# A change to a kernel

A Trainium2 kernel in raw Bass. Each change is traced through the code before it is run; then its result is given, and at the end why.

## The inputs

From the reference program:

~~~python
D_MODEL = 2048
BATCH = 1
SEQ = 256
DEPTH = 2
CHUNK = 64
RET_WIDTH = D_MODEL // 2
RET_HEADS = 4
RET_HEAD_DIM = RET_WIDTH // RET_HEADS
ROPE_BASE = 10000.0
RET_GN_EPS = 1e-5
RWKV_WIDTH = D_MODEL - RET_WIDTH
RWKV_HEAD_DIM = 64
RWKV_HEADS = RWKV_WIDTH // RWKV_HEAD_DIM
RWKV_LN_EPS = 64e-5
DECAY_RANK = _rwkv_lora_rank(1.8, 0.5)
ICLR_RANK = _rwkv_lora_rank(1.8, 0.5)
VRES_RANK = _rwkv_lora_rank(1.3, 0.5)
GATE_RANK = _rwkv_lora_rank(0.6, 0.8)
RET_IN = 4 * RET_WIDTH
RWKV_IN = 3 * RWKV_WIDTH + DECAY_RANK + ICLR_RANK + GATE_RANK
EVEN_IN = RET_IN + RWKV_IN
LRU_WIDTH = D_MODEL
LRU_BLOCK = 256
LRU_BLOCKS = LRU_WIDTH // LRU_BLOCK
CONV_WIDTH = 4
LRU_C = 8.0
D_FF = 4 * D_MODEL
NORM_EPS = 1e-6
N_EVEN = (DEPTH + 1) // 2
N_ODD = DEPTH // 2
kernel_name = 'hybrid_retention_rwkv7_rglru_trunk'
~~~

The reference program's inputs, by name, type and shape:

~~~text
x: float32 [1, 256, 2048]
ev_norm: float32 [1, 2048]
ev_w_in: float32 [1, 2048, 7456]
ev_w_out: float32 [1, 2048, 2048]
rw_mu: float32 [1, 3360]
rw_w0: float32 [1, 1024]
rw_w2: float32 [1, 64, 1024]
rw_a0: float32 [1, 1024]
rw_a2: float32 [1, 64, 1024]
rw_g2: float32 [1, 160, 1024]
rw_k_k: float32 [1, 1024]
rw_k_a: float32 [1, 1024]
rw_r_k: float32 [1, 16, 64]
rw_lnx_w: float32 [1, 1024]
rw_lnx_b: float32 [1, 1024]
rw_v0: float32 [0, 1024]
rw_v1: float32 [0, 1024, 32]
rw_v2: float32 [0, 32, 1024]
od_norm: float32 [1, 2048]
od_w_in: float32 [1, 2048, 4096]
od_conv_w: float32 [1, 4, 2048]
od_conv_b: float32 [1, 2048]
od_gx_w: float32 [1, 8, 256, 256]
od_gx_b: float32 [1, 2048]
od_ga_w: float32 [1, 8, 256, 256]
od_ga_b: float32 [1, 2048]
od_lam: float32 [1, 2048]
od_w_out: float32 [1, 2048, 2048]
ff_norm: float32 [2, 2048]
ff_w1: float32 [2, 2048, 8192]
ff_w2: float32 [2, 8192, 2048]
final_norm: float32 [2048]
~~~

## The kernel

This version passes the check below. Parts that the changes do not touch are left out, as marked.

~~~python
from contextlib import ExitStack
import concourse.bass as bass
from concourse import mybir
ALU = mybir.AluOpType
ACT = mybir.ActivationFunctionType
AX_X = mybir.AxisListType.X
F32 = mybir.dt.float32
F32R = mybir.dt.float32r
P = 128
T = 256
HALVES = T // P
D = 2048
KT = D // P
WIDE = 512
# ... lines 15 to 42 left out
def trunk(nc, x_in, params, consts, cossin, rdecay, ev_w_in, ev_w_out, rw_w2, rw_a2, rw_g2, od_w_in, gx_w, ga_w,
          od_w_out, ff_w1, ff_w2, final_norm, out):
    ctx = ExitStack()
    with ctx:
# ... lines 47 to 49 left out
        def sem(name):
            if name not in sems:
                sems[name] = ctx.enter_context(nc.semaphore(name))
            return sems[name]
# ... lines 54 to 69 left out
        x = lasting("x", [P, HALVES, D])
# ... lines 71 to 77 left out
        ssq = lasting("ssq", [P, 4, HALVES])
        rstd = lasting("rstd", [P, HALVES])
        lam = lasting("lam", [P, 6, KT])
        stg = lasting("stg", [P, 2, HALVES, WIDE])
        junk = lasting("junk", [P, WIDE])
# ... lines 83 to 90 left out
        ret_tok = early("ret_tok", [P, 8, HALVES, WIDE])
# ... lines 92 to 110 left out
        table_d = rt("table_d", [P, RET_HEADS, HALVES, T])
        scores = rt("scores", [P, 2, HALVES, T])
        rstat, rmean, rdev = (rw("rstat", [P, HALVES, 6]), rw("rmean", [P, RET_HEADS, HALVES, 2]),
                              rw("rdev", [P, RET_HEADS, HALVES]))
# ... lines 115 to 133 left out
        hi_ready, lo_ready, unit_used = sem("hi_ready"), sem("lo_ready"), sem("unit_used")
        t_done = [sem("t_done0"), sem("t_done1")]
        x_landed = [sem(f"x_landed{k}") for k in range(4)]
        x_updated, ssq_done = sem("x_updated"), sem("ssq_done")
# ... lines 138 to 140 left out
        def wait_count(eng, s, value):
            if not isinstance(value, int) or value > 0:
                eng.wait_ge(s, value)
# ... lines 144 to 147 left out
        def split_hi(act, n, j, wide=WIDE):
            act.wait_ge(raw_landed[j % RING], 16 * (2 * n + j // RING + 1))
            wait_count(act, unit_used, 8 * n + j - RING + 1)
            act.activation(w_hi[:, j % RING, :, 0:wide], raw[:, j % RING, :, 0:wide], ACT.Copy).then_inc(hi_ready, 1)
        def split_lo(dve, n, j, wide=WIDE):
            dve.wait_ge(hi_ready, 8 * n + j + 1)
            dve.tensor_tensor(w_lo[:, j % RING, :, 0:wide], raw[:, j % RING, :, 0:wide],
                              w_hi[:, j % RING, :, 0:wide], ALU.subtract).then_inc(lo_ready, 1)
        def multiply_part(pe, n, part, lhs, bank, wide=WIDE):
# ... lines 157 to 167 left out
        def multiply_unit(pe, n, j, lhs, bank, wide=WIDE):
            for part in range(4 * j, 4 * j + 4):
                multiply_part(pe, n, part, lhs, bank, wide)
        def sp_group(sp, g, w, row0, col0, side=None):
            for j in range(UNITS):
                row = row0 + (D // 2 if j < UNITS // 2 else -(D // 2)) if g.get("swap") else row0
                load_unit(sp, g["n"], j, w, row, col0, g["wide"])
                if side:
                    side("sp", sp, j)
        def pe_group(pe, g, lhs, prev=None, side=None):
            if g["free"]:
                pe.wait_ge(*g["free"])
            for j in range(UNITS):
                if j == 2 and prev:
                    pe_post(pe, prev)
                if callable(g["need"]):
                    g["need"](pe, j)
                elif g["need"] is not None and j in (0, 6):
                    pe.wait_ge(lhs_ready, g["need"][j // 6])
                multiply_unit(pe, g["n"], j, lhs, g["bank"], g["wide"])
                if side:
                    side("pe", pe, j)
        def act_group(act, g, prev=None, side=None):
            for j in range(UNITS):
                split_hi(act, g["n"], j, g["wide"])
                if j == 2 and prev:
                    act_evacuate(act, prev)
                if j == 5 and prev:
                    act_after_transpose(act, prev)
                if side:
                    side("act", act, j)
        def dve_group(dve, g, prev=None, side=None):
            for j in range(UNITS):
                split_lo(dve, g["n"], j, g["wide"])
                if j == 2 and prev:
                    dve_evacuate(dve, prev)
                if j == 5 and prev:
                    dve_after_transpose(dve, prev)
                if j == 7 and prev:
                    dve_finish_norm(dve, prev)
                if side:
                    side("dve", dve, j)
        def act_evacuate(act, g):
            if g["post"] in ("square", "z"):
                act.wait_ge(unit_used, 8 * (g["n"] + 1))
                act.wait_ge(rstd_ready, g["norm"])
                wait_count(act, t_done[g["bank"]], g["tused"])
                for h in range(HALVES):
                    last = act.activation(stg[:, g["bank"], h, 0:g["wide"]], acc[2 * g["bank"] + h][:, 0:g["wide"]],
                                          g.get("func", ACT.Relu if g["post"] == "square" else ACT.Copy),
                                          scale=rstd[:, h:h + 1])
                    last.then_inc(stg_written, 1)
        def pool_square(pool, g):
            pool.wait_ge(stg_written, 2 * g["stg"] + 2)
            s = stg[:, g["bank"], :, :]
            pool.tensor_tensor(s, s, s, ALU.mult).then_inc(squared, 1)
        def pe_post(pe, g):
            b = g["bank"]
            if g["post"] == "x":
                if not g["transposed"]:
                    return
                if g.get("loaded"):
                    pe.wait_ge(x_landed[g["col"] // WIDE], 16)
                else:
                    pe.wait_ge(x_updated, g["xu"] + 1)
                src = lambda h, c: x[:, h, g["col"] + c * P:g["col"] + (c + 1) * P]
            else:
                if g["post"] == "square":
                    pe.wait_ge(squared, g["hid"] + 1)
                else:
                    pe.wait_ge(stg_written, 2 * g["stg"] + 2)
                src = lambda h, c: stg[:, b, h, c * P:min((c + 1) * P, g["wide"])]
            if g["tp"]:
                pe.wait_ge(*g["tp"])
            for c in range(-(-g["wide"] // P)):
                for h in range(HALVES):
                    s = src(h, c)
# ... lines 245 to 267 stand in the diff
            if g["post"] == "square":
                act.wait_ge(t_done[b], g["tused"] + 1)
                for c in range(2):
                    t = (hidA_hi if g["g"] < 2 else hidB_hi)[:, (4 * g["g"] + 2 * c) % 8:(4 * g["g"] + 2 * c) % 8 + 2, :]
                    act.activation(t, tp[2 * b + c][:, :].rearrange("p (c t) -> p c t", c=2), ACT.Copy).then_inc(t_hi, 1)
        def dve_evacuate(dve, g):
            if g["post"] == "x" and not g.get("loaded"):
                dve.wait_ge(unit_used, 8 * (g["n"] + 1))
                for h in range(HALVES):
                    xs = x[:, h, g["col"]:g["col"] + WIDE]
                    last = dve.tensor_tensor(xs, acc[2 * g["bank"] + h][:, :], xs, ALU.add)
                last.then_inc(x_updated, 1)
        def dve_after_transpose(dve, g):
            b = g["bank"]
            if g["post"] == "x":
                if g["transposed"]:
                    for c in range(4):
                        kt = g["col"] // P + c
                        dve.wait_ge(t_hi, g["thi"] + 2 * (c // 2) + 2)
                        last = dve.scalar_tensor_tensor(xT_lo[:, kt, :], tp[2 * b + c // 2][:, (c % 2) * T:(c % 2 + 1) * T],
                                                        pcol(g["gain"], kt), xT_hi[:, kt, :], ALU.mult, ALU.subtract)
                        last.then_inc(lhs_ready, 1)
                if g["col"] == 3 * WIDE and g.get("summed", True):
                    dve.wait_ge(ssq_done, HALVES * (g["xs"] + 1))
                    dve.tensor_reduce(rstd[:, :], ssq[:, :, :].rearrange("p g h -> p h g"), AX_X, ALU.add).then_inc(var_ready, 1)
                    dve.wait_ge(var_ready, 2 * g["norm"] - 1)
                    dve.tensor_scalar(rstd[:, :], rstd[:, :], 1.0 / D, NORM_EPS, ALU.mult, ALU.add).then_inc(var_ready, 1)
            if g["post"] == "square":
                for c in range(2):
                    k = (4 * g["g"] + 2 * c) % 8
                    a, l = (hidA_hi, hidA_lo) if g["g"] < 2 else (hidB_hi, hidB_lo)
                    dve.wait_ge(t_hi, g["thi"] + c + 1)
                    dve.tensor_tensor(l[:, k:k + 2, :], tp[2 * b + c][:, :].rearrange("p (c t) -> p c t", c=2),
                                      a[:, k:k + 2, :], ALU.subtract).then_inc(lhs_ready, 1)
            if g["post"] == "z":
                for c in range(-(-g["wide"] // (2 * P))):
                    dve.wait_ge(t_done[b], g["tused"] + 1)
                    g["move"](dve, c, tp[2 * b + c]).then_inc(z_ready, 1)
        def dve_finish_norm(dve, g):
            if g["post"] == "x" and g["col"] == 3 * WIDE and g.get("summed", True):
                dve.wait_ge(std_ready, g["norm"])
                dve.reciprocal(rstd[:, :], rstd[:, :]).then_inc(rstd_ready, 1)
        def step(role, eng, g, w, row0, col0, lhs, prev, side=None):
            if role == "sp":
                sp_group(eng, g, w, row0, col0, side)
            elif role == "pe":
                pe_group(eng, g, lhs, prev, side)
            elif role == "act":
                act_group(eng, g, prev, side)
            elif role == "dve":
                dve_group(eng, g, prev, side)
            elif prev and prev["post"] == "square":
                pool_square(eng, prev)
        def finish(role, eng, prev):
            if role == "pe":
                pe_post(eng, prev)
            elif role == "act":
                act_evacuate(eng, prev)
                act_after_transpose(eng, prev)
            elif role == "dve":
                dve_evacuate(eng, prev)
                dve_after_transpose(eng, prev)
                dve_finish_norm(eng, prev)
            elif role == "pool" and prev["post"] == "square":
                pool_square(eng, prev)
        def load_posts(gain):
            return [dict(post="x", loaded=True, transposed=True, gain=gain, col=k * WIDE, bank=k % 2, wide=WIDE,
                         tused=k // 2, tp=(lhs_ready, 4 * (k - 1)) if k > 1 else None, xu=0, xs=k, thi=4 * k,
                         lhs=4 * k, norm=1) for k in range(4)]
        def residual(c, k, gain, q=0, last=True):
            return dict(n=c["n"] + k, bank=k % 2, post="x", col=k * WIDE, transposed=last and gain is not None, gain=gain,
                        summed=last, wide=WIDE, tused=c["tused"][k % 2] + k // 2, xu=c["xu"] + k, xs=c["xs"] + k,
                        thi=c["thi"] + 4 * k, lhs=c["lhs"] + 4 * k, tp=(lhs_ready, c["lhs"] + 4 * max(k - 1, 0)),
                        norm=c["norm"] + 1)
        def mlp_group(c, q, g, gain):
            n, lhs0 = c["n"] + 8 * q, c["lhs"] + 8 * q
            if g < 4:
                free = (x_updated, c["xu"] + 4 * (q - 1) + g + 3) if g < 2 else (stg_written, 2 * (c["stg"] + 4 * q + g - 1))
                return dict(n=n + g, bank=g % 2, post="square", g=g, wide=WIDE, free=free, need=(c["lhs"] - 4, c["lhs"]),
# ... lines 347 to 350 left out
            at = dict(n=n + 4, tused=[t + 2 * q + 2 for t in c["tused"]], xu=c["xu"] + 4 * q, xs=c["xs"], thi=c["thi"] + 8 * q + 8,
                      lhs=lhs0 + 8, norm=c["norm"])
            r = residual(at, k, gain, last=last)
            r["free"] = (stg_written, 2 * (c["stg"] + 4 * q + g - 1)) if k < 2 else (x_updated, at["xu"] + k - 1)
# ... lines 355 to 371 left out
        def after_mlp(c, gain):
            t = 4 if gain else 0
            return dict(n=c["n"] + 32, tused=[v + 8 + t // 2 for v in c["tused"]], stg=c["stg"] + 16, hid=c["hid"] + 16,
                        xu=c["xu"] + 16, xs=c["xs"] + 4, thi=c["thi"] + 32 + 4 * t, lhs=c["lhs"] + 32 + 4 * t,
# ... lines 376 to 380 left out
        rho_t, em_t = junk[:, 0:T], junk[:, T:2 * T]
# ... lines 382 to 386 left out
        LORA = dict(n=0, bank=0, post="z", wide=LORA_W, free=None, need=(12, 16), tused=2, stg=0, norm=1,
                    tp=(lhs_ready, 16), move=lora_move)
        def rkv(i, odd):
# ... lines 390 to 392 left out
            return dict(n=1 + v, bank=1 - odd, post="z", wide=WIDE, need=None, stg=1 + v, norm=1, move=move,
# ... lines 394 to 396 left out
        RET_N, RET_STG = 7, 7
        def once(eng, name, count):
            eng.wait_ge(sem(name), count)
# ... lines 400 to 414 left out
        def over_chunks(col, wide=P):
            return con[:, col:col + wide].rearrange("p (o n) -> p o n", o=1).broadcast_to((P, NCHUNK, wide))
# ... lines 417 to 483 left out
        def dve_front_sum(dve, q, bank=acc[0]):
            dve.wait_ge(sem("kk_sum_done"), q + 1)
            dve.tensor_scalar(nrm_t, bank[:, 0:T], 1e-24, None, ALU.max).then_inc(sem("kk_sum_read"), 1)
# ... lines 487 to 506 left out
        def act_front_square(act, q):
            act.wait_ge(sem("mixed"), 3 * q + 3)
            act.activation(b_t, z_at(q, K_BLOCK), ACT.Square, scale=pcol_at("k_k", q)).then_inc(sem("kk_square"), 1)
        def act_front_tanh(act, q, bank=acc[1]):
# ... lines 511 to 519 left out
        def act_front_root(act, q):
            act.wait_ge(sem("kk_sum_read"), q + 1)
# ... lines 522 to 528 left out
        def pe_front_lora(pe, q, bank=acc[1]):
# ... lines 530 to 534 left out
        def pe_front_sum(pe, q, bank=acc[0]):
# ... lines 536 to 538 left out
            mm(bank[:, 0:T], ones, b_t).then_inc(sem("kk_sum_done"), 1)
        def pe_mean(pe, n, bank=acc[0]):
# ... lines 541 to 543 left out
        def pe_variance(pe, n, bank=acc[0]):
# ... lines 545 to 549 left out
        def dve_centre(dve, n, bank=acc[0]):
            dve.wait_ge(sem("mean_done"), n + 1)
            dve.scalar_tensor_tensor(cen_t, bank[:, 0:T], -1.0 / CHUNK, out_t, ALU.mult, ALU.add).then_inc(sem("centred"), 1)
        def act_centre_square(act, n):
            act.wait_ge(sem("centred"), n + 1)
            act.activation(csq_t, cen_t, ACT.Square).then_inc(sem("centred_square"), 1)
        def dve_variance(dve, n, bank=acc[0]):
# ... lines 557 to 570 left out
        def dve_gate(dve, own, n, bank=acc[0]):
# ... lines 572 to 599 left out
        def rwkv_dve(dve, p, norm, front):
            g, q = RET_N + p, p + 1
# ... lines 602 to 623 left out
            split_lo(dve, g, 2)
            split_lo(dve, g, 3)
            for l in range(1, LEVELS):
# ... lines 627 to 633 left out
                if l == 2:
                    split_lo(dve, g, 4)
# ... lines 636 to 643 left out
                if l == 4:
                    split_lo(dve, g, 5)
# ... lines 646 to 652 left out
            split_lo(dve, g, 6)
            if norm:
                dve_result_lo(dve, p - 1)
            for c in range(NCHUNK - 1):
# ... lines 657 to 669 left out
                if c == 0:
                    split_lo(dve, g, 7)
                if c == 1 and front:
                    dve_front_kk(dve, front_own, q)
            if front:
                dve.wait_ge(sem("inv_t_done"), LEVELS * (p + 1))
                dve_front_keys(dve, q)
                split_lo(dve, g + 1, 0)
# ... lines 678 to 681 left out
                split_lo(dve, g + 1, 1)
            own.end()
        def rwkv_act(act, p, norm, front):
            g, q = RET_N + p, p + 1
# ... lines 686 to 689 left out
            split_hi(act, g, 2)
            split_hi(act, g, 3)
# ... lines 692 to 699 left out
            for l in range(LEVELS):
# ... lines 701 to 705 left out
                if l == 1:
                    split_hi(act, g, 4)
                    if front:
                        act_front_tanh(act, q)
                if l == 2:
                    split_hi(act, g, 5)
                if l == 3:
                    if norm:
                        act_result_hi(act, p - 1)
                    split_hi(act, g, 6)
# ... lines 716 to 718 left out
            for c in range(NCHUNK):
# ... lines 720 to 723 left out
                if c == 0:
                    split_hi(act, g, 7)
                    if front:
                        act_front_root(act, q)
                if front:
# ... lines 729 to 731 left out
                    if c == 2:
                        split_hi(act, g + 1, 0)
# ... lines 734 to 736 left out
            for h in range(HALVES):
                act.activation(ret_tok[:, bass.ds(p, 1), h, :].rearrange("p o n -> p (o n)"), acc[2 + h][:, :], ACT.Copy,
                               scale=rstd[:, h:h + 1]).then_inc(stg_written, 1)
            if front:
                split_hi(act, g + 1, 1)
        def more(pe, p, parts, m):
            due = min(32, parts[0] + m)
            for part in range(parts[1], due):
                multiply_part(pe, RET_N + p, part, xT, 1)
            parts[:] = due, max(due, parts[1])
        def rwkv_pe(pe, p, norm, front, parts):
# ... lines 748 to 766 left out
            last.then_inc(sem("tokens_done"), 1)
            if norm:
                pe_variance(pe, p - 1)
            more(pe, p, parts, 2)
            pe.wait_ge(sem("seen_ready"), 3 * p + 3)
            for c in range(NCHUNK):
                last = nc.tensor.transpose(tp[3][:, c * P:(c + 1) * P], beta_bd[:, c, :], ident)
            last.then_inc(sem("tokens_done"), 1)
            more(pe, p, parts, 2)
            pe.wait_ge(sem("inv_start"), p + 1)
            for c in range(NCHUNK):
                last = nc.tensor.transpose(tp[1][:, c * P:(c + 1) * P], key_bd[:, c, :], ident)
            last.then_inc(sem("inv_t_done"), 1)
            if front:
                pe_front_lora(pe, p + 1)
            pe.wait_ge(sem("tokens_ready"), 3 * p + 2)
            for l in range(1, LEVELS):
                more(pe, p, parts, 1)
                pe.wait_ge(sem("level_ready"), 5 * p + l)
                pe.wait_ge(sem("inv_t_ready"), LEVELS * p + l)
                for c in range(NCHUNK):
                    last = mm(tp[2][:, c * P:(c + 1) * P], level_a[:, c, :], inv_t[:, c, :])
                last.then_inc(sem("y_done"), 1)
                more(pe, p, parts, 2)
                pe.wait_ge(sem("w_ready"), 5 * p + l)
                if l > 1:
                    pe.wait_ge(sem("inv_ready"), 4 * p + l - 1)
                for c in range(NCHUNK):
                    last = mm(tp[1][:, c * P:(c + 1) * P], key_bd[:, c, :], beta_bd[:, c, :])
                last.then_inc(sem("inv_t_done"), 1)
                if l < LEVELS - 1:
                    for c in range(NCHUNK):
                        last = mm(tp[0][:, c * P:(c + 1) * P], beta_bd[:, c, :], key_bd[:, c, :])
                    last.then_inc(sem("inv_done"), 1)
                if l == 3 and front:
                    pe_front_sum(pe, p + 1)
            pe.wait_ge(sem("tokens_ready"), 3 * p + 3)
            for c in range(NCHUNK):
                s, v = state[:, c % 2, :], v_tok[:, c, :]
                if c:
                    pe.wait_ge(sem("state_ready"), 3 * p + c)
                    mm(tp[2][:, 0:P], kappa_bd[:, c, :], s, last=False)
                mm(tp[2][:, 0:P], seen_v[:, c, :], v, first=(c == 0)).then_inc(sem("rhs_done"), 1)
                if c == 0:
                    if front:
                        pe.wait_ge(sem("kk_sum_read"), p + 2)
                    else:
                        pe.wait_ge(sem("gated"), p)
                    mm(acc[0][:, 0:T], ones, sq_t).then_inc(sem("bonus_done"), 1)
                more(pe, p, parts, 1)
                if c == 0:
                    pe.wait_ge(sem("inv_t_ready"), LEVELS * (p + 1))
                pe.wait_ge(sem("rhs_ready"), NCHUNK * p + c + 1)
                mm(tp[3][:, 0:P], inv_t[:, c, :], rhs_u[:, :]).then_inc(sem("u_done"), 1)
                more(pe, p, parts, 1)
                pe.wait_ge(sem("u_ready"), NCHUNK * p + c + 1)
                if c < NCHUNK - 1:
                    mm(tp[0][:, 0:P], key_tok[:, c, :], v, last=False)
                    mm(tp[0][:, 0:P], beta_tok[:, c, :], u_bd[:, :], first=False).then_inc(sem("state_done"), 1)
                y = tp[1][:, c * CHUNK:(c + 1) * CHUNK]
                if c:
                    mm(y, s, chunks(rho_t)[:, c, :], last=False)
                mm(y, v, seen_y[:, 1, c, :], first=(c == 0), last=False)
                last = mm(y, u_bd[:, :], seen_y[:, 0, c, :], first=False)
            last.then_inc(sem("out_done"), 1)
            more(pe, p, parts, 32)
        def first_front(role, eng, j):
            if role == "dve":
                if j == 0:
                    once(eng, "masks_landed", 16)
                    rwkv_prepare_dve(eng)
                if j == 5:
# ... lines 839 to 844 stand in the diff
                    dve_front_key(eng, own, 0)
                    dve_front_kk(eng, own, 0)
            elif role == "act":
                if j == 3:
                    rwkv_prepare_act(eng)
                if j == 6:
# ... lines 851 to 856 stand in the diff
            elif role == "pe":
                if j == 6:
                    once(eng, "masks_landed", 16)
                    once(eng, "lora_inputs", 4)
                    eng.wait_ge(stg_written, 12)
                    pe_front_sum(eng, 0, acc[2])
                    pe_front_lora(eng, 0, acc[3])
        def even_in(role, eng, prev, parts):
            step(role, eng, LORA, ev_w_in, 0, RET_IN + 3 * RET_W, xT, prev)
            if role == "sp":
                eng.dma_start(con[:, P:], consts[:, P:]).then_inc(sem("masks_landed"), 16)
            step(role, eng, rkv(0, 0), ev_w_in, 0, RET_IN, xT, LORA)
            with eng.Fori(0, 2) as i:
# ... lines 870 to 881 stand in the diff
            if role == "pe":
                more(eng, 0, parts, 4)
        def rwkv(role, eng, parts):
            LAST = RW_BLOCKS - 1
            if role == "sp":
                with eng.Fori(0, RW_BLOCKS) as p:
                    for j in range(UNITS):
                        load_unit(eng, RET_N + p, j, ev_w_in, 0, p * WIDE)
            elif role == "pool":
                once(eng, "rw_zeroed", 11)
                once(eng, "masks_landed", 16)
                load_front_lora(eng, 0)
                load_gate_lora(eng, 0)
                once(eng, "lora_done", 1)
                load_front_lora(eng, 1)
                rwkv_pool(eng, 0, False, True)
                with eng.Fori(1, 4) as p:
                    rwkv_pool(eng, p, True, True)
                load_cos_sin(eng)
                for p in range(4, RW_BLOCKS):
                    rwkv_pool(eng, p, True, p < LAST - 1, turns=2 * (p - 4))
            elif role == "dve":
                once(eng, "z_ready", 14)
                dve_front_keys(eng, 0)
                dve_front_kappa(eng, 0)
                dve_front_rho(eng, 0)
                rwkv_dve(eng, 0, False, True)
                with eng.Fori(1, LAST) as p:
                    rwkv_dve(eng, p, True, True)
                rwkv_dve(eng, LAST, True, False)
            elif role == "act":
                rwkv_act(eng, 0, False, True)
                with eng.Fori(1, LAST) as p:
                    rwkv_act(eng, p, True, True)
                rwkv_act(eng, LAST, True, False)
            elif role == "pe":
                parts[0] = 0
                once(eng, "z_ready", 14)
                rwkv_pe(eng, 0, False, True, parts)
                with eng.Fori(1, LAST) as p:
                    rwkv_pe(eng, p, True, True, [0, 0])
                rwkv_pe(eng, LAST, True, False, [0, 0])
        def ret_view(kind, h, half=None, part=None):
            group, c0 = 2 * kind + h // 2, (h % 2) * 2 * P + (part or 0) * P
            c1 = c0 + (2 * P if part is None else P)
            return ret_tok[:, group, :, c0:c1] if half is None else ret_tok[:, group, half, c0:c1]
        ret_cos, ret_sin = z[:, V_BLOCK:V_BLOCK + 2, 0:P], z[:, V_BLOCK:V_BLOCK + 2, P:2 * P]
        rot_a, rot_b = (z[:, V_BLOCK + i, :].rearrange("p (h n) -> p h n", h=HALVES) for i in (2, 3))
        def load_cos_sin(pool):
            once(pool, "bonus_ready", 2)
            pool.dma_start(z[:, V_BLOCK:V_BLOCK + 2, :], cossin.rearrange("(h p) a c -> p h (a c)", p=P))\
                .then_inc(sem("cs_landed"), 16)
        def rotate_step(pool, item, i):
            t1, t2 = (ret_view(item % 2, item // 2, part=part) for part in range(2))
            products, rotated = sem("rotation_products"), sem("rotated")
            if item == 0 and i == 0:
                once(pool, "bonus_ready", 4)
                once(pool, "stg_written", 2 * (RET_STG + 4))
                once(pool, "cs_landed", 16)
            if i == 0 and item:
                pool.wait_ge(rotated, 2 * item)
            if i in (2, 3):
                pool.wait_ge(products, 4 * item + i - 1)
            if i == 4:
                pool.wait_ge(products, 4 * item + 4)
            out, a, b, op = ((rot_a, t1, ret_sin, ALU.mult), (rot_b, t2, ret_sin, ALU.mult), (t1, t1, ret_cos, ALU.mult),
                             (t2, t2, ret_cos, ALU.mult), (t1, t1, rot_b, ALU.subtract), (t2, t2, rot_a, ALU.add))[i]
            pool.tensor_tensor(out, a, b, op).then_inc(products if i < 4 else rotated, 1)
        RET_DONE = 2 * (RET_STG + 8)
        LAST = RW_BLOCKS - 1
        QK_BANKS = ((2, 3), (0, 1), (2, 3), (0, 1))
        OUT_BANKS = (tp[2], tp[3], tp[0], tp[1])
# ... lines 954 to 957 left out
        def retention(role, eng, g, w):
# ... lines 959 to 961 left out
            elif role == "pool":
# ... lines 963 to 970 left out
            elif role == "dve":
                def mask(h):
# ... lines 973 to 976 left out
                    eng.tensor_tensor(scores[:, h % 2, :, :], SCORE_BANKS[h][:, :].rearrange("p (m n) -> p m n", m=HALVES),
                                      table_d[:, h, :, :], ALU.mult).then_inc(sem("scores_ready"), 1)
                def stats(h):
                    once(eng, "ret_out_done", h + 1)
                    for i in range(HALVES):
                        eng.bn_stats(rstat[:, i, :], OUT_BANKS[h][:, i * T:(i + 1) * T]).then_inc(sem("ret_stats"), 1)
                    once(eng, "ret_stats", 4 * h + 2)
                    for i in range(HALVES):
# ... lines 985 to 989 left out
                def norm(a):
# ... lines 991 to 993 left out
                    for h in (2 * a, 2 * a + 1):
                        for i in range(HALVES):
# ... lines 996 to 999 left out
                for j in range(2):
                    split_lo(eng, n, j)
                mask(0)
                dve_variance(eng, LAST, acc[2])
                split_lo(eng, n, 2)
# ... lines 1005 to 1008 left out
                split_lo(eng, n, 3)
# ... lines 1010 to 1015 left out
                split_lo(eng, n, 4)
# ... lines 1017 to 1019 left out
                split_lo(eng, n, 5)
                norm(1)
                split_lo(eng, n, 6)
# ... lines 1023 to 1026 left out
                split_lo(eng, n, 7)
            elif role == "act":
# ... lines 1029 to 1037 left out
                split_hi(eng, n, 0)
                split_hi(eng, n, 1)
# ... lines 1040 to 1042 left out
                split_hi(eng, n, 2)
                split_hi(eng, n, 3)
# ... lines 1045 to 1048 left out
                split_hi(eng, n, 4)
                for a in range(2):
# ... lines 1051 to 1053 left out
                    split_hi(eng, n, 5 + a)
# ... lines 1055 to 1058 left out
                split_hi(eng, n, 7)
            elif role == "pe":
                def turn(bank, view, name):
                    for part in range(2):
                        for half in range(HALVES):
# ... lines 1064 to 1070 left out
                def score(h):
                    once(eng, "qk_ready", 2 * h + 2)
                    for m in range(HALVES):
# ... lines 1074 to 1077 left out
                def weigh(h):
                    once(eng, "scores_ready", h + 1)
                    for i in range(HALVES):
# ... lines 1081 to 1119 left out
                weigh(3)
                project(16)
                for h in range(RET_HEADS):
                    once(eng, "y_gated", h + 1)
                    turn(Y_BANKS[h], lambda half, part: y_ret(h, half)[:, part * P:(part + 1) * P], "y_turned")
                for j in range(4, UNITS):
                    once(eng, "ret_split", j - 3)
                    multiply_unit(eng, n, j, mixed, 0)
        C_EVEN_OUT = dict(n=15, tused=(6, 5), xu=0, xs=4, thi=16, lhs=16, norm=1)
        def mixed(kt):
            return hid((kt + KT // 2) % KT)
        def even_out_group(k):
            return dict(residual(C_EVEN_OUT, k, "ff_norm0"), swap=True, need=None,
                        free=None if k < 2 else (x_updated, C_EVEN_OUT["xu"] + k - 1))
        def even_projection(role, eng):
            retention(role, eng, even_out_group(0), ev_w_out)
            for k in range(1, 4):
                step(role, eng, even_out_group(k), ev_w_out, 0, k * WIDE, mixed, even_out_group(k - 1))
            return even_out_group(3)
        def out_projection(role, eng, c, w, gain, free, tp_first, need, prev=None, side=None):
            def g(k):
                r = residual(c, k, gain)
                r["free"] = free(k) if k < 2 else (x_updated, c["xu"] + k - 1)
                r["need"] = need if k == 0 else None
                if k < 2 and tp_first:
                    r["tp"] = tp_first
                return r
            for k in range(4):
                step(role, eng, g(k), w, 0, k * WIDE, hid, prev, side if k == 0 else None)
                prev = g(k)
            return prev
        C_MLP0 = dict(n=19, tused=(8, 7), stg=15, hid=0, xu=4, xs=8, thi=32, lhs=32, norm=2)
        C_ODD = after_mlp(C_MLP0, "od_norm")
        ODD_STG, ODD_Z = C_ODD["stg"], 14
        def branch(v):
            k = v % 4
            def move(dve, c, bank):
                return dve.tensor_copy(x_raw[:, 4 * k + 2 * c:4 * k + 2 * c + 2, CONV - 1:],
                                       bank[:, :].rearrange("p (c t) -> p c t", c=2))
            if v < 2:
                free, tp_free = (x_updated, C_ODD["xu"] - 1 + v), (lhs_ready, C_ODD["lhs"])
            else:
                free, tp_free = (stg_written, 2 * (ODD_STG + v - 1)), (z_ready, ODD_Z + 2 * (v - 1))
            if 3 <= v <= 6:
                tp_free = (sem("gates_read"), 8 * (v - 2))
            if 4 <= v <= 7:
                free = (sem("gates_read"), 8 * (v - 3))
            return dict(n=C_ODD["n"] + v, bank=v % 2, post="z", wide=WIDE, free=free, tp=tp_free, move=move,
                        need=(C_ODD["lhs"] - 4, C_ODD["lhs"]) if v == 0 else None, stg=ODD_STG + v, norm=C_ODD["norm"],
                        tused=C_ODD["tused"][v % 2] + v // 2, func=ACT.Gelu_apprx_tanh if v >= 4 else ACT.Copy)
        def branch_step(role, eng, v, prev):
            step(role, eng, branch(v), od_w_in, 0, (D if v < 4 else 0) + (v % 4) * WIDE, xT, prev,
                 odd_side(v) if v >= 2 else None)
        def prepare_lambda(role, eng):
            src = par[:, COLS["lam"][0]:COLS["lam"][0] + KT]
            a, e, zz, z2, q, out8 = (lam[:, i, :] for i in range(6))
            if role == "dve":
                own = Own(eng, "lambda_own")
                own(eng.tensor_scalar(zz, src, -1.0, None, ALU.mult))
                own(eng.tensor_tensor(a, src, zz, ALU.max))
                own(eng.tensor_scalar(out8, zz, 0.0, None, ALU.max))
                once(eng, "lambda_exp", 1)
                own(eng.tensor_scalar(q, e, 2.0, None, ALU.add))
                own(eng.reciprocal(q, q))
                own(eng.tensor_tensor(zz, e, q, ALU.mult))
                own(eng.tensor_tensor(z2, zz, zz, ALU.mult))
                own(eng.tensor_scalar(q, z2, 1.0 / 15, None, ALU.mult))
                for odd in (13, 11, 9, 7, 5, 3):
                    own(eng.scalar_tensor_tensor(q, q, 1.0 / odd, z2, ALU.add, ALU.mult))
                own(eng.scalar_tensor_tensor(q, q, 1.0, zz, ALU.add, ALU.mult))
                own(eng.scalar_tensor_tensor(out8, q, 2.0, out8, ALU.mult, ALU.add))
                eng.tensor_scalar(out8, out8, -LRU_C, None, ALU.mult).then_inc(sem("lambda_ready"), 1)
# ... lines 1192 to 1198 stand in the diff
            for i in taps:
                j = CONV - 1 - i
                for b in (2 * n, 2 * n + 1):
                    view, tap = x_raw[:, b, j:j + T], par[:, COLS["conv_w"][0] + KT * j + b:COLS["conv_w"][0] + KT * j + b + 1]
                    if i == 0:
                        ins = dve.tensor_scalar(conv[:, b, :], view, tap, pcol("conv_b", b), ALU.mult, ALU.add)
                    else:
                        ins = dve.scalar_tensor_tensor(conv[:, b, :], view, tap, conv[:, b, :], ALU.mult, ALU.add)
                    ins.then_inc(sem("conv_step"), 1)
                once(dve, "conv_step", 8 * n + 2 * i + 2)
        def odd_gate_banks(v, n):
            b = v % 2
            return (tp[2 * b], tp[2 * b + 1]) if n % 2 == 0 else (acc[2 - 2 * b], acc[3 - 2 * b])
        def odd_gates_pe(pe, v, n):
            once(pe, "conv_step", 8 * n + 8)
            once(pe, f"gate_w_landed{n % 2}", 32 * (n // 2 + 1))
            if n % 2 == 0:
                once(pe, "z_ready", ODD_Z + 2 * (v - 1))
            else:
                once(pe, "stg_written", 2 * (ODD_STG + v))
            for i in range(2):
                for jh in range(2):
                    for ih in range(2):
                        last = nc.tensor.matmul(odd_gate_banks(v, n)[i][:, jh * T:(jh + 1) * T],
                                                gate_w[:, n % 2, i, ih, jh * P:(jh + 1) * P],
                                                conv[:, 2 * n + ih, :], start=(ih == 0), stop=(ih == 1))
            last.then_inc(sem("gates_done"), 1)
        def odd_gates_act(act, v, n):
            once(act, "gates_done", n + 1)
            for i, (t, bias) in enumerate(((gate_x, "gx_b"), (gate_a, "ga_b"))):
                for jh in range(2):
                    act.activation(t[:, 2 * n + jh, :], odd_gate_banks(v, n)[i][:, jh * T:(jh + 1) * T], ACT.Sigmoid,
                                   bias=pcol(bias, 2 * n + jh)).then_inc(sem("gates_read"), 1)
        def load_gate_w(sp, n):
            if n >= 2:
                once(sp, "gates_done", n - 1)
            for i, w in enumerate((gx_w, ga_w)):
                sp.dma_start(gate_w[:, n % 2, i, :, :], w[n].rearrange("(i p) j -> p i j", p=P))\
                   .then_inc(sem(f"gate_w_landed{n % 2}"), 16)
        def odd_product(role, eng, k):
            a, c = ((hidA_hi, hidA_lo) if k < 2 else (hidB_hi, hidB_lo)), 4 * (k % 2)
            if role == "pool":
                once(eng, "scanned", k + 1)
                once(eng, "z_ready", ODD_Z + 8 + 2 * (k + 1))
                eng.tensor_tensor(quad(gate_t, k), quad(gate_t, k), x_raw[:, 4 * k:4 * k + 4, CONV - 1:], ALU.mult)\
                   .then_inc(sem("odd_mixed"), 1)
            elif role == "act":
                once(eng, *(("root_in", k + 3) if k < 2 else ("scanned", k + 1)))
                once(eng, "odd_mixed", k + 1)
                eng.activation(a[0][:, c:c + 4, :], quad(gate_t, k), ACT.Copy).then_inc(sem("odd_hi"), 1)
            elif role == "dve":
                once(eng, "odd_hi", k + 1)
# ... lines 1251 to 1256 stand in the diff
                    act.activation(t[:, kt, :], gate_a[:, kt, :], func, scale=lam[:, 5, kt:kt + 1]).then_inc(sem(name), 1)
        def odd_roots(act, k):
            once(act, "root_in", k + 1)
            act.activation(quad(gate_t, k), quad(gate_t, k), ACT.Sqrt, scale=-1.0).then_inc(sem("roots_ready"), 1)
        def odd_root_input(dve, k):
            once(dve, "squares_ready", k + 1)
            dve.scalar_tensor_tensor(quad(gate_t, k), quad(gate_a, k), 1.0, quad(gate_t, k), ALU.add, ALU.mult)\
               .then_inc(sem("root_in"), 1)
            dve.memset(quad(conv, k)[:, :, 0:1], 0.0).then_inc(sem("restarts_set"), 1)
        def odd_scan(dve, k):
            once(dve, "inputs_ready", k + 1)
            once(dve, "restarts_set", k + 1)
            flat = lambda t: quad(t, k).rearrange("p c t -> p (c t)")
            dve.tensor_tensor_scan(flat(gate_t), flat(conv), flat(gate_x), 0.0, ALU.mult, ALU.add).then_inc(sem("scanned"), 1)
        def odd_pool(pool):
            def bx(k):
                once(pool, "gates_read", 8 * (k + 1))
                pool.tensor_tensor(quad(gate_x, k), quad(gate_x, k), quad(conv, k), ALU.mult).then_inc(sem("bx_ready"), 1)
            for k in range(4):
                bx(k)
                once(pool, "decays_ready", 4 * k + 4)
                once(pool, "tangents_ready", 4 * k + 4)
                pool.tensor_tensor(quad(gate_a, k), quad(conv, k), quad(conv, k), ALU.mult).then_inc(sem("squares_ready"), 1)
                once(pool, "roots_ready", k + 1)
                pool.tensor_tensor(quad(gate_x, k), quad(gate_x, k), quad(gate_t, k), ALU.mult).then_inc(sem("inputs_ready"), 1)
                if k == 3:
                    odd_product("pool", pool, 0)
                    odd_product("pool", pool, 1)
            for k in (2, 3):
                odd_product("pool", pool, k)
        def odd_side(v):
            def side(role, eng, j):
                if role == "dve":
                    if v == 2 and j == 0:
                        eng.memset(x_raw[:, :, 0:CONV - 1], 0.0).then_inc(sem("odd_zeroed"), 1)
                        once(eng, "odd_zeroed", 1)
                    if v <= 5 and j in (0, 1, 3, 4):
                        once(eng, "z_ready", ODD_Z + 2 * (v - 1))
                        odd_conv(eng, 2 * (v - 2) + j // 3, (0, 1) if j % 3 == 0 else (2, 3))
                    if 4 <= v <= 7 and j == 6 - (v == 7):
                        odd_root_input(eng, v - 4)
                    if 5 <= v <= 7 and j == 2:
                        odd_scan(eng, v - 5)
                    if v == 7 and j == 7:
                        odd_scan(eng, 3)
                    if v == 8 and j in (0, 1, 3, 6):
                        odd_product("dve", eng, (0, 1, 3, 6).index(j))
                elif role == "act":
                    if 3 <= v <= 6 and j == 7:
                        for n in (2 * (v - 3), 2 * (v - 3) + 1):
                            odd_gates_act(eng, v, n)
                    if 4 <= v <= 7 and j == 3:
                        odd_decays(eng, v - 4)
                    if 5 <= v <= 7 and j == 0:
                        odd_roots(eng, v - 5)
                    if v == 7 and j == 6:
                        odd_roots(eng, 3)
                    if v == 7 and j == 7:
                        odd_product("act", eng, 0)
                    if v == 8 and j in (0, 1, 6):
                        odd_product("act", eng, (0, 1, 6).index(j) + 1)
                elif role == "pe":
                    if 3 <= v <= 6 and j in (1, 4):
                        odd_gates_pe(eng, v, 2 * (v - 3) + j // 4)
                elif role == "sp":
                    if v == 2 and j in (0, 1):
                        load_gate_w(eng, j)
                    if 3 <= v <= 5 and j == 6 or 4 <= v <= 6 and j == 1:
                        load_gate_w(eng, 2 * (v - 2) if j == 6 else 2 * (v - 3) + 1)
            return side
        C_ODD_OUT = dict(C_ODD, n=C_ODD["n"] + 8, tused=[t + 4 for t in C_ODD["tused"]])
        C_MLP1 = dict(n=C_ODD["n"] + 12, tused=[t + 6 for t in C_ODD["tused"]], stg=C_ODD["stg"] + 8, hid=C_ODD["hid"],
                      xu=C_ODD["xu"] + 4, xs=C_ODD["xs"] + 4, thi=C_ODD["thi"] + 16, lhs=C_ODD["lhs"] + 16,
# ... lines 1330 to 1358 left out
        def _(sp):
            sp.dma_start(ident, consts[:, CIDENT:CIDENT + P]).then_inc(tables_landed, 16)
            for k in range(4):
                sp.dma_start(x[:, :, k * WIDE:(k + 1) * WIDE],
                             x_in[:, k * WIDE:(k + 1) * WIDE].rearrange("(h p) n -> p h n", p=P)).then_inc(x_landed[k], 16)
# ... lines 1364 to 1370 left out
            for k in range(4):
                for h in range(HALVES):
                    sp.wait_ge(out_ready, HALVES * k + h + 1)
                    sp.dma_start(out[h * P:(h + 1) * P, k * WIDE:(k + 1) * WIDE],
                                 x[:, h, k * WIDE:(k + 1) * WIDE]).then_inc(out_stored, 16)
            sp.wait_ge(out_stored, 16 * 4 * HALVES)
# ... lines 1377 to 1385 left out
        def _(dve):
# ... lines 1387 to 1392 left out
            for k in range(4):
                for h in range(HALVES):
                    xs = x[:, h, k * WIDE:(k + 1) * WIDE]
                    dve.scalar_tensor_tensor(xs, xs, rstd[:, h:h + 1], gain_row[:, k * WIDE:(k + 1) * WIDE],
# ... lines 1397 to 1425 left out
def kernel(**inputs):
# ... lines 1427 to 1434 left out
    table = dict(mu=a["rw_mu"], w0=a["rw_w0"], a0=a["rw_a0"], k_k=a["rw_k_k"], k_a=a["rw_k_a"], r_k=a["rw_r_k"],
# ... lines 1436 to 1453 left out
~~~

## The check

Each version is built for the chip and then run in the instruction-level simulator with its race detector on. The run must end, and the outputs must be finite and agree with the reference within bounds. A version can fail by a data race, a semaphore race, a deadlock, NaN or inf, wrong values, a read of memory that it has not written, or a refusal by the build. The simulator fills memory that was never written with NaN and refuses most reads of bytes that still belong to an earlier tile.

## Change 1, to the kernel above

~~~diff
--- before.py
+++ after.py
@@ -245,23 +245,29 @@
                     last = nc.tensor.transpose(tp[2 * b + c // 2][0:s.shape[1], (c % 2) * T + h * P:(c % 2) * T + (h + 1) * P],
                                                s, ident)
             last.then_inc(t_done[b], 1)
+        def act_squares(act, g, col):
+            for h in range(HALVES):
+                if g.get("loaded"):
+                    act.wait_ge(x_landed[col // WIDE], 16)
+                else:
+                    act.wait_ge(x_updated, g["xu"] + 1)
+                wait_count(act, ssq_done, HALVES * g["xs"] + h)
+                act.activation(junk[:, :], x[:, h, col:col + WIDE], ACT.Square,
+                               accum_out=ssq[:, col // WIDE, h:h + 1]).then_inc(ssq_done, 1)
         def act_after_transpose(act, g):
             b = g["bank"]
             if g["post"] == "x" and g.get("summed", True):
-                for h in range(HALVES):
-                    if g.get("loaded"):
-                        act.wait_ge(x_landed[g["col"] // WIDE], 16)
-                    else:
-                        act.wait_ge(x_updated, g["xu"] + 1)
-                    wait_count(act, ssq_done, HALVES * g["xs"] + h)
-                    act.activation(junk[:, :], x[:, h, g["col"]:g["col"] + WIDE], ACT.Square,
-                                   accum_out=ssq[:, g["col"] // WIDE, h:h + 1]).then_inc(ssq_done, 1)
+                if not g.get("loaded"):
+                    act_squares(act, g, g["col"])
                 if g["transposed"]:
                     act.wait_ge(t_done[b], g["tused"] + 1)
                     for c in range(4):
                         kt = g["col"] // P + c
                         act.activation(xT_hi[:, kt, :], tp[2 * b + c // 2][:, (c % 2) * T:(c % 2 + 1) * T], ACT.Copy,
                                        scale=pcol(g["gain"], kt)).then_inc(t_hi, 1)
+                if g.get("loaded") and g["col"] == 3 * WIDE:
+                    for k in range(4):
+                        act_squares(act, dict(g, xs=g["xs"] - 3 + k), k * WIDE)
                 if g["col"] == 3 * WIDE and g.get("summed", True):
                     act.wait_ge(var_ready, 2 * g["norm"])
                     act.activation(rstd[:, :], rstd[:, :], ACT.Sqrt).then_inc(std_ready, 1)
@@ -839,6 +845,7 @@
                     once(eng, "z_ready", 12)
                     dve_front_mix(eng, 0)
                 if j == 7:
+                    split_lo(eng, RET_N, 0)
                     own = Own(eng, "front_own", 0, 7)
                     dve_front_sum(eng, 0, acc[2])
                     dve_front_decay(eng, own, 0)
@@ -851,6 +858,7 @@
                     act_front_square(eng, 0)
                     act_front_v(eng, 0)
                 if j == 7:
+                    split_hi(eng, RET_N, 0)
                     act_front_tanh(eng, 0, acc[3])
                     act_front_exp(eng, 0)
                     act_front_root(eng, 0)
@@ -870,12 +878,12 @@
                 step(role, eng, rkv(i, 1), ev_w_in, 0, RET_IN + (2 * i + 1) * WIDE, xT, rkv(i, 0))
                 step(role, eng, rkv(i + 1, 0), ev_w_in, 0, RET_IN + (2 * i + 2) * WIDE, xT, rkv(i, 1))
             step(role, eng, rkv(2, 1), ev_w_in, 0, RET_IN + 5 * WIDE, xT, rkv(2, 0), first_front)
-            for j in range(2):
-                if role == "act":
-                    split_hi(eng, RET_N, j)
-                elif role == "dve":
-                    split_lo(eng, RET_N, j)
-            if role == "pe":
+            if role == "act":
+                split_hi(eng, RET_N, 1)
+            elif role == "dve":
+                split_lo(eng, RET_N, 1)
+            elif role == "pe":
+                eng.wait_ge(sem("kk_sum_read"), 1)
                 eng.wait_ge(sem("tanh_ready"), 2)
                 more(eng, 0, parts, 4)
             finish(role, eng, rkv(2, 1))
@@ -1192,7 +1200,6 @@
             else:
                 once(eng, "lambda_own", 2)
                 eng.activation(e, a, ACT.Exp, scale=-1.0).then_inc(sem("lambda_exp"), 1)
-                once(eng, "lambda_ready", 1)
         def quad(t, i, n=4):
             return t[:, n * i:n * i + n, :]
         def odd_conv(dve, n, taps):
@@ -1251,6 +1258,7 @@
                 eng.tensor_tensor(a[1][:, c:c + 4, :], quad(gate_t, k), a[0][:, c:c + 4, :], ALU.subtract)\
                    .then_inc(sem("odd_split"), 1)
         def odd_decays(act, k):
+            once(act, "lambda_ready", 1)
             once(act, "bx_ready", k + 1)
             for t, func, name in ((conv, ACT.Exp, "decays_ready"), (gate_t, ACT.Tanh, "tangents_ready")):
                 for kt in range(4 * k, 4 * k + 4):
~~~

### Trace

1. The hunks in order.
- `act_squares(act, g, col)` is split out of `act_after_transpose`. It touches `x`, `junk`, `ssq`, `x_landed`, `x_updated`, `ssq_done`. Loaded posts now square all four columns in the post with `col == 3 * WIDE`, after the xT_hi copies.
- `first_front`, dve, j == 7: `split_lo(eng, RET_N, 0)` comes first (`raw`, `w_hi`, `w_lo`, slot 0; `hi_ready`, `lo_ready`).
- `first_front`, act, j == 7: `split_hi(eng, RET_N, 0)` comes first (`raw`, `w_hi`, slot 0; `unit_used`, `hi_ready`).
- `even_in`: only unit 1 is split after the step; PE gains a wait `kk_sum_read >= 1` before `more`.
- `prepare_lambda` on act loses `once(eng, "lambda_ready", 1)`, and `odd_decays` gains it.

2. Squares of the loaded posts, counts. `load_posts` gives `xs=k`. At the last post xs = 3, so `dict(g, xs=g["xs"] - 3 + k)` gives xs = 0, 1, 2, 3. The waits `wait_count(act, ssq_done, HALVES * g["xs"] + h)` are 0 (skipped), 1, 2, 3, ..., 7, each followed by one increment. The total is 8. DVE waits `HALVES * (g["xs"] + 1)` = 8 with its own g, whose xs is still 3. `dict(g, ...)` copies, so the post itself is not altered. Consecutive writes of `junk` are separated by those waits. `ssq[:, col // WIDE, h:h + 1]` covers all eight cells before `tensor_reduce` reads them.

3. Are the bytes of x there? The copied dict keeps `loaded`, so the wait is `x_landed[col // WIDE]` at 16, indexed with the `col` argument and not with `g["col"]`. Each column is guarded by its own semaphore. The first DVE write of x is a residual add of the even output. The norm chain `ssq_done`, `var_ready`, `rstd_ready` orders it after the squares, since its operands come from scaled projections. That closes the read.

4. Could the new order in the last loaded post deadlock? Act waits `t_done[b]`, does four copies with `t_hi`, then eight squares needing only `x_landed` and its own count, then `var_ready >= 2`. DVE waits `t_hi` for the copies, then `ssq_done` 8, then produces both `var_ready` increments. PE's transposes need `x_landed` and `lhs_ready` 8 (`tp` for k = 3), which come from DVE after earlier copies. No arrow returns to the squares. If this post is `prev` of LORA, `split_hi` of units 6 and 7 comes after it, and DVE's matching `split_lo` also comes after its own `dve_after_transpose`; that is consistent.

5. Non-loaded posts: `if not g.get("loaded"): act_squares(act, g, g["col"])` runs in the old place with the same waits, 1 per half. The `summed` test still surrounds it. Nothing changes there. `junk` also holds `rho_t` and `em_t`. Those belong to the RWKV part, which follows `rstd_ready`, so the loaded squares are finished by then.

6. Early `split_hi(eng, RET_N, 0)`. RET_N = 7, and `16 * (2 * n + j // RING + 1)` with eight units implies RING = 4. The wait is `unit_used >= 8*7 + 0 - 4 + 1` = 53, which means unit (6, 4) has been used. The current step is rkv(2, 1), v = 5, n = 6. PE's blocking hook for j == 6 runs after `multiply_unit` of units 4, 5 and 6, so 53 is reached whether or not PE is then held. The raw wait is 16*15 = 240 on slot 0. SP loads n = 7 from `rwkv`; slot 0 last held (6, 4), whose split finished several units before. The waits inside `load_unit` are left out. On the printed lines the load depends on nothing that the j == 7 hook produces.

7. Early `split_lo(eng, RET_N, 0)`. It waits `hi_ready >= 57`. Act issued (6, 7) as 56 just before the hook, and (7, 0) makes 57. The order on both engines stays (6,7), (7,0), (7,1), (7,2), the last in `rwkv_dve` and `rwkv_act`. No unit is split twice or dropped: unit 0 in the hook, unit 1 in `even_in`. The overwrite of `w_lo` slot 0 follows `hi_ready` 57, which follows `unit_used` 53. The tensors' own shapes and engine are those of the old call.

8. What did the old place of `split_lo` order? PE's first parts of n = 7 use `multiply_part(pe, RET_N + p, part, xT, 1)`, bank 1, which is `acc[2]` and `acc[3]` by `acc[2 * g["bank"] + h]`. The hook puts the key sum in `acc[2]` and the LoRA product in `acc[3]`. `lo_ready` 57 used to come after `dve_front_sum` on the strict-FIFO DVE queue; now it comes before. Could PE then start a group over `acc[2]` while DVE still reads it? The Trainium skill's PSUM page says a TensorE write meeting a VectorE read in one bank and quadrant is a collision, so this would be a fault without a guard.

9. The guard: `eng.wait_ge(sem("kk_sum_read"), 1)` stands before `more(eng, 0, parts, 4)`. The increment is on the very instruction that reads the bank, `dve.tensor_scalar(nrm_t, bank[:, 0:T], ...).then_inc(sem("kk_sum_read"), 1)`, and q = 0 makes 1. The later waits, `q + 1` and `p + 2`, match one increment per q. `acc[3]` is read by `act_front_tanh(eng, 0, acc[3])`, whose body is left out; the retained `tanh_ready` 2 was already the guard on that read, and no other act or dve hook call is given `acc[3]`. Old contents of acc[2] and acc[3] from rkv(2, 0) are evacuated at stg_written 12, awaited in the PE hook. This closes the collision.

10. Can that new PE wait hang? `kk_sum_read` needs `kk_sum_done`, issued by PE at j == 6, and DVE's `split_lo` (7, 0), which needs act's `split_hi` (step 6). PE still multiplies (6, 7), whose splits precede the hook on both engines. Act's tanh needs the LoRA product, issued at PE j == 6 too. Nothing waits for PE's `more`. Unit (7, 0) covers the four parts of `more`, so unit 1 is not needed there.

11. Later PE work that leaned on the old order: `rwkv` waits `once(eng, "z_ready", 14)`, and DVE makes that in `finish`, after the whole hook and after `split_lo` of unit 1. PE's view of the DVE front is therefore restored before `rwkv_pe`. `finish` itself transposes `stg` into `tp[0..1]` behind `stg_written`, away from acc[2] and acc[3].

12. Lambda. Act writes `e` after `lambda_own` 2 and signals `lambda_exp`; DVE goes on to write `lam[:, 5]` with `lambda_ready`. The reader is `scale=lam[:, 5, kt:kt + 1]` in `odd_decays`, now behind `once(act, "lambda_ready", 1)`. The count stays 1 on all four calls, k = 0..3, and never decreases in the lines given. Did act rely on the removed wait otherwise? Between `lambda_own` 2 and `lambda_ready` the DVE writes only rows of `lam`; earlier DVE work, and the landing of `par` read by it, is still covered by `lambda_own` 2. Act reads no other row of `lam` afterwards in the printed lines.

13. Weighing. No race, cycle or missing count was found. The riskiest access is PE's n = 7 accumulation into `acc[2]` after the earlier split, and the added `kk_sum_read` wait orders it. The residue lies in `load_unit` and in the left-out callers. The forecast is that the version ends with the same values as before.

Verdict before the run: it passes the check (chance of passing: 88 in 100).

### Result

The version passed the check.

## Why change 1 passed

A near version failed with a data race:

~~~text
PsumBankConflict: PSUM bank conflict (core 0): PE WRITE(acc2) and the earlier DVE READ(acc2) both use PSUM bank 2, partitions 0-31, and nothing orders them: the earlier instruction is DVE instruction #137 and engine PE is only synchronized with DVE instructions through #136.
[cut]
~~~

From that version to this one:

~~~diff
--- before.py
+++ after.py
@@ -884,4 +884,5 @@
                 split_lo(eng, RET_N, 1)
             elif role == "pe":
+                eng.wait_ge(sem("kk_sum_read"), 1)
                 eng.wait_ge(sem("tanh_ready"), 2)
                 more(eng, 0, parts, 4)
~~~

The weak place is `acc[2]`. `dve_front_sum(eng, 0, acc[2])` reads it with `dve.tensor_scalar(nrm_t, bank[:, 0:T], ...)`. The first parts of group `RET_N` then accumulate in bank 1, which is `acc[2]` and `acc[3]` by `acc[2 * g["bank"] + h]`.

In the kernel before the change, `split_lo(eng, RET_N, 0)` stood after the whole hook on the DVE queue. A PE that waited for that split, through a wait inside the left-out `multiply_part`, was thereby ordered after the sum's read. The change issues the split before `dve_front_sum`, so `lo_ready` 57 no longer covers that read, and `tanh_ready` comes from ScalarE.

The added `eng.wait_ge(sem("kk_sum_read"), 1)` restores the order, because the reading instruction itself makes that increment.

The near version differs only by lacking this line. Its message names PE's write and DVE's read of `acc2`, with PE synchronized through DVE #136 and the read at #137. Likely #136 is the moved split and #137 the `tensor_scalar`; the message prints ids, not source lines.

The deciding rule is in the message and in the Trainium skill's PSUM page: two engines on one bank and quadrant must be ordered. The page says such a collision raises an error on hardware; no chip run of the near version is shown.

The trace in hindsight. The forecast was right. Steps 8 and 9 decided it: the split moved ahead of the sum's read, and the `kk_sum_read` wait replaced the lost order. The near version's message bears out both.

One sentence of step 10, "Nothing waits for PE's `more`", is false as written: those four parts use unit (7, 0), and `split_hi(act, g, 4)` in `rwkv_act` waits `unit_used` for 8*7 + 4 - 4 + 1 = 57, that unit. That split comes after the hook on the ScalarE queue, so nothing that PE's new wait needs depends on it, and the step's conclusion of no hang stands. The recount agrees: 16*15 = 240, 56 - 4 + 1 = 53, `hi_ready` 57, eight squares, `stg_written` 12.

Step 6 rested on the left-out `load_unit`, step 9 on the left-out body of `act_front_tanh`, and steps 8 and 10 on the left-out waits of `multiply_part`. The pass settles, for the simulator, the doubts over loading and deadlock that step 13 left open.

To carry over. When an instruction whose semaphore another engine waits on is moved earlier on its queue, list the reads it now precedes, and check that, for each PSUM bank they use, some wait still covers those reads before the other engine writes it.
